# A change to a kernel

A Trainium2 kernel in raw Bass. Each change is traced through the code before it is run; then its result is given, and at the end why.

## The inputs

From the reference program:

~~~python
D_MODEL = 2048
BATCH = 1
SEQ = 512
DEPTH = 1
GRID_W = 64
ROPE_THETA = 10000.0
Q_BLOCK = 128
RMS_EPS = 1e-6
MLA_HEADS = 8
MLA_Q_RANK = 512
MLA_KV_RANK = 256
MLA_NOPE_DIM = 128
MLA_ROPE_DIM = 64
MLA_V_DIM = 128
GQA_HEADS = 8
GQA_KV_HEADS = 2
GQA_HEAD_DIM = 128
GQA_GROUP = GQA_HEADS // GQA_KV_HEADS
N_EXPERTS = 16
EC_CAPACITY = 2
EXPERT_FF = 1024
IN_WIDTHS = (
    MLA_Q_RANK,
    MLA_KV_RANK,
    MLA_ROPE_DIM,
    GQA_HEADS * GQA_HEAD_DIM,
    GQA_KV_HEADS * GQA_HEAD_DIM,
    GQA_KV_HEADS * GQA_HEAD_DIM,
    D_MODEL,
    D_MODEL,
)
IN_COLS = sum(IN_WIDTHS)
IN_SPLITS = tuple(int(s) for s in np.cumsum(IN_WIDTHS)[:-1])
kernel_name = "hybrid_mla_gqa_axial_ec_moe_encoder"
_drawn_inputs = setup_inputs
def setup_inputs(seed: int = 0) -> dict:
    key = jax.random.key(seed)
    ks = jax.random.split(key, 24)
    f32 = jnp.float32
    L = DEPTH
    def w(k, shape, fan_in):
        return jax.random.normal(k, shape, f32) * (fan_in ** -0.5)
    def gain(k, shape):
        return 1.0 + 0.02 * jax.random.normal(k, shape, f32)
    return {
        "x": jax.random.normal(ks[0], (BATCH, SEQ, D_MODEL), f32),
        "c": jax.random.normal(ks[1], (BATCH, D_MODEL), f32),
        "w_ada": w(ks[2], (L, D_MODEL, 6 * D_MODEL), D_MODEL),
        "b_ada": 0.02 * jax.random.normal(ks[3], (L, 6 * D_MODEL), f32),
        "g_mix": gain(ks[4], (L, D_MODEL)),
        "w_in": w(ks[5], (L, D_MODEL, IN_COLS), D_MODEL),
        "g_cq": gain(ks[6], (L, MLA_Q_RANK)),
        "g_ckv": gain(ks[7], (L, MLA_KV_RANK)),
        "w_uq": w(ks[8], (L, MLA_Q_RANK, MLA_HEADS * (MLA_NOPE_DIM + MLA_ROPE_DIM)), MLA_Q_RANK),
        "w_ukv": w(ks[9], (L, MLA_KV_RANK, MLA_HEADS * (MLA_NOPE_DIM + MLA_V_DIM)), MLA_KV_RANK),
        "g_qn": gain(ks[10], (L, GQA_HEAD_DIM)),
        "g_kn": gain(ks[11], (L, GQA_HEAD_DIM)),
        "w_br_a": w(ks[12], (L, MLA_HEADS * MLA_V_DIM, D_MODEL), MLA_HEADS * MLA_V_DIM),
        "w_br_b": w(ks[13], (L, GQA_HEADS * GQA_HEAD_DIM, D_MODEL), GQA_HEADS * GQA_HEAD_DIM),
        "w_out": w(ks[14], (L, D_MODEL, D_MODEL), D_MODEL),
        "g_ffn": gain(ks[15], (L, D_MODEL)),
        "w_router": w(ks[16], (L, D_MODEL, N_EXPERTS), D_MODEL),
        "w_e_gate": w(ks[17], (L, N_EXPERTS, D_MODEL, EXPERT_FF), D_MODEL),
        "w_e_up": w(ks[18], (L, N_EXPERTS, D_MODEL, EXPERT_FF), D_MODEL),
        "w_e_down": w(ks[19], (L, N_EXPERTS, EXPERT_FF, D_MODEL), EXPERT_FF),
        "g_final": gain(ks[20], (D_MODEL,)),
    }
def setup_inputs(seed=0):
    import zlib
    import numpy as np
    out = dict(_drawn_inputs(seed))
    spreads = {}
    factors = {'g_mix': 6.085,
     'g_cq': 8.0,
     'g_ckv': 8.0,
     'g_qn': 8.0,
     'g_kn': 7.905,
     'g_ffn': 2.917,
     'g_final': 2.875}
    for name, (base, spread) in spreads.items():
        noise = np.random.default_rng([zlib.crc32(name.encode()), seed]).standard_normal(out[name].shape)
        drawn = base * np.exp(spread * noise) if base else spread * noise
        out[name] = __import__('jax').numpy.asarray(drawn.astype(out[name].dtype))
    for name, factor in factors.items():
        out[name] = (out[name] * factor).astype(out[name].dtype)
    return out
~~~

## The kernel

This version passes the check below. Parts that the changes do not touch are left out, as marked.

~~~python
import math
from contextlib import ExitStack
import numpy as np
import concourse.bass as bass
from concourse import mybir
P = 128
D = 2048
S = 512
T = S // P
KD = D // P
QR, KVR, ROPE, DH = 512, 256, 64, 128
HM, HG, KVG = 8, 8, 2
LAT = QR + KVR + ROPE
GQ = (HG + 2 * KVG) * DH
NE, FF = 16, 1024
CAP = 2 * S // NE
W = 512
# ... lines 18 to 38 left out
PAIRS = NE // 2
ROWS = 2
KG = KD // ROWS
DJ = ROWS // 2
# ... lines 43 to 49 stand in the diff
    def tables(pos):
        a = pos.astype(np.float32)[:, None] * freqs[None, :]
        return np.cos(a).astype(np.float32), np.sin(a).astype(np.float32)
    t = np.arange(S)
    c1, s1 = tables(t)
    cr, sr = tables(t // 64)
    cc, sc = tables(t % 64)
# ... lines 57 to 70 stand in the diff
                  consts, sig_gates, out):
    F32, F32R = mybir.dt.float32, mybir.dt.float32r
    ALU, ACT, AX = mybir.AluOpType, mybir.ActivationFunctionType, mybir.AxisListType
# ... lines 74 to 90 left out
    with ctx:
        KB = 1024
# ... lines 93 to 101 left out
        def at(region, offset, name, shape, dt=F32):
            size = 4 * math.prod(shape[1:])
            assert offset + size <= sizes[region], (name, offset, size)
            return nc.alloc_sbuf_tensor_at(name, shape, dt, offset=base[region] + offset)
# ... lines 106 to 108 left out
        ada_tile = at("ada", 0, "ada_tile", [P, NADA, ADA_W])
        ada_acc = at("ada", 16 * KB, "ada_acc", [P, ADA_W])
        sil32 = at("ada", 16 * KB, "sil32", [P, KD, 32])
        zeros = at("ada", 18 * KB, "zeros", [P, W])
# ... lines 113 to 115 left out
        wq = at("ada", 0, "wq", [P, 2, 4, 256])
        wkv = at("ada", 8 * KB, "wkv", [P, 2, 2, 256])
        q_stage = at("ada", 0, "q_stage", [P, T, DH])
        k_stage = at("ada", 2 * KB, "k_stage", [P, T, DH])
        cqT = at("ada", 12 * KB, "cqT", [P, 4, S])
        gt_row = at("ada", 0, "gt_row", [P, D])
        sel = at("ada", 8 * KB, "sel", [P, T, 2, CAP])
# ... lines 123 to 128 stand in the diff
        hT_lo = at("A", 32 * KB, "hT_lo", [P, KD, S], F32R)
        oT_hi = at("A", 0, "oT_hi", [P, KD, S], F32R)
        oT_lo = at("A", 32 * KB, "oT_lo", [P, KD, S], F32R)
        mT_hi = at("A", 0, "mT_hi", [P, KD, S], F32R)
        mT_lo = at("A", 32 * KB, "mT_lo", [P, KD, S], F32R)
        xgT = at("A", 0, "xgT", [P, KD, 2, CAP])
        heT = at("A", 8 * KB, "heT", [P, 8, P])
        sg = at("A", 12 * KB, "sg", [P, 2, W])
        y32 = [at("A", (16 + 2 * i) * KB, f"y32_{i}", [P, W]) for i in range(4)]
# ... lines 138 to 149 stand in the diff
        res = [at("A", 8 * i * KB, f"res{i}", [P, D]) for i in (0, 1, 6, 7)]
        x_sb = at("B", 0, "x_sb", [P, T, D])
        zc = at("B", 0, "zc", [P, T, LAT])
        zg = at("B", 13 * KB, "zg", [P, T, GQ])
        mT = at("B", 0, "mT", [P, KD, S])
        x1 = at("B", 5 * KB, "x1", [P, T, D])
        probs1 = at("B", 0, "probs1", [P, T, S])
        xT = at("C", 0, "xT", [P, KD, S])
# ... lines 158 to 166 left out
        rope_gc = at("C", 22 * KB, "rope_gc", [P, T, 2, 32])
        rope_gs = at("C", 23 * KB, "rope_gs", [P, T, 2, 32])
# ... lines 169 to 190 left out
        def small(name, shape, dt=F32):
            o = small_at[0]
            small_at[0] += (4 * math.prod(shape[1:]) + 31) // 32 * 32
            return at("small", o, name, shape, dt)
        ident = small("ident", [P, P])
        iota = small("iota", [P, 64])
        qtab = small("qtab", [P, S])
        ones = small("ones", [P, P])
        modcol = small("modcol", [P, 96])
        bcol = small("bcol", [P, 96])
        pcol = small("pcol", [P, 54])
        siluc = small("siluc", [P, 16])
        a1 = small("a1", [P, KD])
        ssq = small("ssq", [P, 16])
        rstd = small("rstd", [P, 16])
        unused = small("unused", [P, 1])
        ssq2 = small("ssq2", [P, T, 4])
        zssq = small("zssq", [P, 16, T])
        zr = small("zr", [P, 16, T])
# ... lines 210 to 221 stand in the diff
        bank = [ctx.enter_context(nc.psum_tensor(f"bank{i}", [P, W], F32)) for i in range(8)]
        def sem(name):
            return ctx.enter_context(nc.semaphore(name))
# ... lines 225 to 251 left out
        nmx_seq, rinv_seq = sem("nmx_seq"), sem("rinv_seq")
        pT_done, pT_ready, pv_done, o_hi, o_lo = sem("pT_done"), sem("pT_ready"), sem("pv_done"), sem("o_hi"), sem("o_lo")
# ... lines 254 to 265 stand in the diff
        gather_done, xg_ready, sgm_ready, silu_ready, he_ready = (
            sem("gather_done"), sem("xg_ready"), sem("sgm_ready"), sem("silu_ready"), sem("he_ready"))
# ... lines 268 to 279 left out
        def _(sp):
            def load_chunk(n, c, src):
                sp.wait_ge(lo_ready, n + 1)
                width = src.shape[2]
                sp.dma_start(stage[:, c % NSTAGE, :, 0:width], src).then_inc(stage_full[c % NSTAGE], 16)
# ... lines 285 to 287 left out
            for row, n, src in ((32, 16, c[0]), (0, 16, g_mix[0]), (16, 16, g_ffn[0]), (48, 4, g_cq[0]), (52, 2, g_ckv[0])):
                sp.dma_start(prow[row:row + n, :], src.rearrange("(k p) -> k p", p=P)).then_inc(rows_in, 16)
# ... lines 290 to 292 left out
            sp.dma_start(ident[:, :], consts[:, C_ID:C_FOLD]).then_inc(ident_in, 16)
            for t in range(T):
                sp.dma_start(x_sb[:, t, :], x_v[:, t, :]).then_inc(x_in[t], 16)
            for dst, a, b in ((iota, C_IOTA, C_QTAB), (qtab, C_QTAB, C_KC)):
                sp.dma_start(dst[:, :], consts[:, a:b]).then_inc(consts_in, 16)
# ... lines 298 to 346 left out
            for c8 in range(8):
                load_gqa(24 + c8)
                half, u = c8 // 4, c8 % 4
                if c8 < NCOR:
                    sp.wait_ge(hT_lo_ready, 2 * KD)
# ... lines 352 to 390 left out
            sp.wait_ge(ada_done, NADA + KD * (ADA_BLOCKS - ADA_FIRST))
# ... lines 392 to 397 left out
            def load_gates(ab, j):
                sp.dma_start(sg_in[:, ab, :, :], sig_v[:, ds(KD * ab + 4 * j, 4), :]).then_inc(sg_full[ab], 16)
# ... lines 400 to 411 left out
                sp.wait_ge(acc_free, G_BR + 8 * j + 4)
                load_gates(1, j)
# ... lines 414 to 419 stand in the diff
            with sp.Fori(1, 4) as j:
                for c8 in range(8):
                    load_chunk(N_OUT + 8 * j + c8, c8, w_out_v[:, 2 * c8:2 * c8 + 2, ds(W * j, W)])
            def load_expert_chunk(p, c, last_pair):
                stage_of, g, e = c // (2 * KG), c % (2 * KG) // 2, c % 2
                slot = e_slot[c % NSLOT]
                if stage_of == 2 and last_pair:
                    half, m = g // (KG // 2), g % (KG // 2)
                    dst, src = slot[:, :, :], w_down_half_v[m, 2 * p + e, :, :, half * 2 * W:(half + 1) * 2 * W]
                else:
                    src = (w_gate_v, w_up_v, w_down_v)[stage_of][g][:, ds(2 * p + e, 1), :]
                    dst = slot[:, :, :].rearrange("p j n -> p (j n)").unsqueeze(1)
                sp.dma_start(dst, src).then_inc(e_full[c % NSLOT], 16)
            for cc in range(NSLOT):
# ... lines 434 to 437 left out
                elif cc == 11:
                    sp.wait_ge(lsub_ready, 1)
# ... lines 440 to 457 left out
        def _(pe):
            mm = nc.tensor.matmul
            pe.sem_inc(chunk_used, NSPLIT)
# ... lines 461 to 479 left out
            def dense_block(n0, g0, chunks, k0, act_hi, act_lo, weights_stationary, ready=None, ready_from=0, before=None, free_from=None):
                for cc in range(chunks):
# ... lines 482 to 487 left out
                    for b in range(4):
# ... lines 489 to 491 left out
                        for i, (a, w) in enumerate(passes):
                            if b == 0 and i == 2:
                                pe.wait_ge(lo_ready, n0 + cc + 1 + NSTAGE)
                            for kk in range(2):
                                first = cc == 0 and i == 0 and kk == 0
# ... lines 497 to 531 left out
            def latent_chunk(n, between):
# ... lines 533 to 536 left out
                for b in range(4):
# ... lines 538 to 545 left out
                    for i, (a, w) in enumerate([(hT_hi, w_hi), (hT_lo, w_hi), (hT_hi, w_lo)]):
                        if b == 0 and i == 2:
                            pe.wait_ge(lo_ready, N_Z + n + 1 + NSTAGE)
                        for kk in range(2):
                            first = cc == 0 and i == 0 and kk == 0 and not (second and b != 2)
# ... lines 551 to 604 left out
            for i in range(7):
                if i >= 4:
                    pe.wait_ge(pro_ready, i - 3)
                for t in range(T):
                    src = kr2[:, t, :] if i == 6 else zc[:, t, i * P:(i + 1) * P]
# ... lines 610 to 631 left out
            def scores_mla(H):
                for qb in range(4):
# ... lines 634 to 637 left out
                    mm(bank[qb][:, :], qn[:, qb * P:(qb + 1) * P], kn[:, :], start=False, stop=True).then_inc(s_done, 1)
            def attend(Hp, b):
                pe.wait_ge(p_ready, Hp + 1)
                def times_v(kt):
# ... lines 642 to 644 left out
                    mm(bank[4][:, :], v_sb[:, b, kt, :], pT[:, kt % 2, :], start=kt == 0, stop=kt == 3).then_inc(pv_done, 1)
# ... lines 646 to 674 left out
            with pe.Fori(0, 2) as n:
                for g in range(4):
# ... lines 677 to 685 left out
                    for qb in range(4):
                        pe.wait_ge(exp_done, 4 * H + qb + 1)
                        mm(bank[qb][:, :], qn[:, qb * P:(qb + 1) * P], kn[:, :], start=True, stop=True).then_inc(s_done, 1)
# ... lines 689 to 693 left out
            def gate_row(q, diag):
                pe.wait_ge(diag_ready, q + 1)
                mm(bank[5][:, :], ones[:, :], diag[:, :, :], start=True, stop=True).then_inc(row_done, 1)
# ... lines 697 to 700 left out
                dense_block(N_BR + 4 + 8 * j, G_BR + 4 + 8 * j, 4, 8, oT_hi, oT_lo, True)
            def transpose_x1(jb, i):
# ... lines 703 to 709 stand in the diff
                    last = nc.tensor.transpose(bank[4 + i % 2][:, t * P:(t + 1) * P], x1_rows[:, k // ROWS, :, k % ROWS], ident[:, :])
# ... lines 711 to 719 stand in the diff
                        transpose_x1(jb, cc - 2)
                    if cc >= 4:
                        logits(jb, cc - 4)
# ... lines 723 to 729 stand in the diff
            dense_block(N_OUT + 8, G_OUT + 4, 8, 0, mT_hi, mT_lo, False, before=route_beside(0))
            pe.wait_ge(shift_ready, 1)
            mm(bank[7][:, 64:64 + NE], shiftT[:, :], ident[0:NE, 0:NE], start=True, stop=True).then_inc(shift_done, 1)
            for j in (2, 3):
                dense_block(N_OUT + 8 * j, G_OUT + 4 * j, 8, 0, mT_hi, mT_lo, False, before=route_beside(j - 1))
            for i in range(6):
                if i < 4:
# ... lines 737 to 758 stand in the diff
                        last = mm(bank[b][:, i * P:(i + 1) * P], xn[:, t, (4 * u + i) * P:(4 * u + i + 1) * P],
                                  sel[:, t, :, :], start=t == 0, stop=t == T - 1)
                last.then_inc(gather_done, 1)
            def scatter(p, jd):
                pe.wait_ge(ylo_ready, 4 * p + jd + 1)
                for t in range(T):
                    if jd > 0:
                        pe.wait_ge(scat_added, 16 * p + 4 * (jd - 1) + t + 1)
                    mm(bank[4 + t][:, :], selT[:, t * P:(t + 1) * P], y_hi[jd % 2][:, :], start=True, stop=False)
                    mm(bank[4 + t][:, :], selT[:, t * P:(t + 1) * P], y_lo[jd][:, :], start=False, stop=True)\
# ... lines 769 to 799 left out
            def pe_pair(p, first, last_pair):
                for g in range(KG):
                    k_end = ROWS * (g + 1)
                    if first:
# ... lines 804 to 806 left out
                            pe.wait_ge(xg_ready, ROWS * g // 4 + 1)
                    elif g == 0:
# ... lines 809 to 816 stand in the diff
                    if g == 0 and not first:
                        pe.wait_ge(y32_ready, 4 * p)
                    up_chunks(p, 2 * KG + 2 * g, 2, g)
                    if ROWS * (g + 1) == 4:
                        if first:
# ... lines 822 to 824 left out
                        for t in range(T):
                            last = nc.tensor.transpose(bank[4][:, t * P:(t + 1) * P], sel[:, t, :, :], ident[:, :])
# ... lines 827 to 846 left out
                if not last_pair:
                    for g in range(KG):
                        down_chunks(p, 4 * KG + 2 * g, g)
                        if DJ * (g + 1) in (4, 6):
                            u = DJ * (g + 1) // 2
                            pe.wait_ge(xg_ready, 4 * p + 3 + u)
                            gather(2 + u, u)
                else:
# ... lines 855 to 857 left out
                            if half == 1 and ROWS * (m + 1) == 4:
                                scatter(p, 0)
# ... lines 860 to 867 stand in the diff
            pe_pair(PAIRS - 1, False, True)
            for jd in (2, 3):
                scatter(PAIRS - 1, jd)
        @block.scalar
        def _(act):
            A = nc.scalar.activation
            def hi(n, c, width=W):
                act.wait_ge(stage_full[c % NSTAGE], 2 * (n - c % NSTAGE) + 16)
                act.wait_ge(chunk_used, n + 1)
                A(w_hi[:, c % NSPLIT, :, 0:width], stage[:, c % NSTAGE, :, 0:width], ACT.Copy).then_inc(hi_ready, 1)
            def load_table(function):
                A(unused[:, :], ones[:, 0:1], function)
            act.sem_inc(acc_free, 4)
            act.sem_inc(exp_done, 4)
            act.sem_inc(v_ready, 1)
            act.wait_ge(cols_ready, 2)
            A(siluc[:, :], pcol[:, 32:48], ACT.Sigmoid).then_inc(sigc_ready, 1)
            def transposed_x(t):
                for i in range(2):
                    act.wait_ge(xT_done, 4 * t + i + 1)
                    A(xT[:, 4 * i:4 * i + 4, t * P:(t + 1) * P], bank[i][:, :].rearrange("p (k q) -> p k q", k=4), ACT.Copy).then_inc(xT_act, 1)
            for t in range(T):
# ... lines 890 to 892 left out
                A(junk[:, :], x_sb[:, t, :], ACT.Square, accum_out=ssq[:, t:t + 1]).then_inc(act_seq, 1)
# ... lines 894 to 898 left out
            def scaled_hi(q):
# ... lines 900 to 903 left out
                for k in range(4 * q, 4 * q + 4):
                    A(hT_hi[:, k, :], xT[:, k, :], ACT.Copy, scale=a1[:, k:k + 1]).then_inc(hT_hi_ready, 1)
            def shifted_hi(k):
                act.wait_ge(ada_col_ready, 2 + k // 8)
                act.wait_ge(hT_lo_ready, k + 1)
                A(xT[:, k, :], xT[:, k, :], ACT.Identity, scale=a1[:, k:k + 1], bias=modcol[:, k:k + 1]).then_inc(h32_ready, 1)
                act.wait_ge(h32_ready, k + 1)
                act.wait_ge(chunk_used, N_Z + k // 2 * 2 + 2 + NSPLIT)
                A(hT_hi[:, k, :], xT[:, k, :], ACT.Copy).then_inc(hT_hi_ready, 1)
# ... lines 913 to 923 left out
            for b in range(4):
                wait_bank(act, 0, b, N_Z + 15)
                A(zc[:, b, 0:QR], bank[b][:, :], ACT.Copy).then_inc(acc_free, 1)
# ... lines 927 to 930 left out
            for b in range(3):
                A(zc[:, b, QR:LAT], bank[4 + b][:, 0:KVW], ACT.Copy).then_inc(acc_free, 1)
            A(zc[:, 3, QR:QR + W - KVW], bank[4][:, KVW:W], ACT.Copy)
            A(zc[:, 3, QR + W - KVW:LAT], bank[5][:, KVW:2 * KVW + KVW - W], ACT.Copy).then_inc(acc_free, 1)
            shifted_hi(2)
            shifted_hi(3)
            def latent_squares(col, size, stat, first):
                for t in range(T):
                    act.wait_ge(act_seq, first + t)
                    A(zjunk[:, 0:size], zc[:, t, col:col + size], ACT.Square, accum_out=zssq[:, stat, t:t + 1]).then_inc(act_seq, 1)
            for j in range(3):
# ... lines 942 to 957 left out
                for b in range(4):
                    act.wait_ge(acc_free, G_Z + 8 + 4 * j + b + 5)
                    for i in range(4):
                        act.wait_ge(act_seq, (4, 20, 44)[j] + 4 * b + i)
                        A(zjunk[:, 0:P], zg[:, b, W * j + P * i:W * j + P * (i + 1)], ACT.Square,
                          accum_out=zssq[:, 4 * j + i, b:b + 1]).then_inc(act_seq, 1)
# ... lines 964 to 983 left out
            def head_inputs_mla(H, b):
# ... lines 985 to 987 left out
                A(v_sb[:, b, :, :], bank[5][:, :].rearrange("p (t d) -> p t d", t=T), ACT.Copy).then_inc(v_ready, 1)
                act.wait_ge(kn_done, H + 1)
                A(kn[:, :], bank[4][:, :], ACT.Copy).then_inc(kn_ready, 1)
            def exponentials(H, b, scale):
                for qb in range(4):
                    act.wait_ge(nmax_ready, 4 * H + qb + 1)
                    A(probs[b][:, qb, :], bank[qb][:, :], ACT.Exp, bias=nmax[:, b, 4 + qb:5 + qb], scale=scale,
                      accum_out=rsum[:, b, qb:qb + 1]).then_inc(exp_done, 1)
            def output_hi(Hp):
                act.wait_ge(pv_done, 4 * Hp + 6)
                A(oT_hi[:, ds(Hp, 1), :], bank[4][:, :].unsqueeze(1), ACT.Copy).then_inc(o_hi, 1)
# ... lines 999 to 1006 left out
            def query(H):
                act.wait_ge(qn_done, H + 1)
                A(qn[:, :], bank[5][:, :], ACT.Copy).then_inc(qn_ready, 1)
# ... lines 1010 to 1024 left out
            with act.Fori(0, 2) as n:
                for g in range(4):
                    H = 4 * n + g + HM
                    if g == 0:
                        act.wait_ge(kn_done, n + HM + 1)
                        A(kn[:, :], bank[4][:, :], ACT.Copy).then_inc(kn_ready, 1)
# ... lines 1031 to 1035 left out
            def merged_hi(tiles, n):
                act.wait_ge(chunk_used, n + NSPLIT)
                for k in tiles:
                    act.wait_ge(mT_ready, k + 1)
                    A(mT_hi[:, k, :], mT[:, k, :], ACT.Copy).then_inc(m_hi, 1)
# ... lines 1041 to 1054 left out
            def square_out(j, t):
                act.wait_ge(x1_ready, 4 * j + t + 1)
                if not isinstance(j, int) or j + t > 0:
                    act.wait_ge(sq2_seq, 4 * j + t)
                A(junk3[:, :], x1[:, t, ds(W * j, W)], ACT.Square, accum_out=ssq2[:, t, ds(j, 1)]).then_inc(sq2_seq, 1)
# ... lines 1060 to 1066 left out
                    if cc >= 4:
                        square_out(j, cc - 4)
# ... lines 1069 to 1074 stand in the diff
                A(xn[:, t, :].rearrange("q (k j p) -> q k j p", j=ROWS, p=P), x1[:, t, :].rearrange("q (k p j) -> q k j p", p=P, j=ROWS),
                  ACT.Copy, scale=rstd[:, 12 + t:13 + t]).then_inc(xn2_ready, 1)
            load_table(ACT.Exp)
            act.wait_ge(lsub_ready, 1)
            A(aff[:, :, 0:NE], slots[:, :, 0:NE], ACT.Exp).then_inc(lexp_ready, 1)
# ... lines 1080 to 1083 left out
            for q in range(4):
                act.wait_ge(row_done, 5 + q)
                A(gt_row[:, q * W:(q + 1) * W], bank[q][:, :], ACT.Copy).then_inc(row_ready, 1)
# ... lines 1087 to 1093 left out
            def y_round(p, jd):
# ... lines 1095 to 1097 left out
                A(y_hi[jd % 2][:, :], y32[jd][:, :], ACT.Copy).then_inc(yhi_ready, 1)
            def final_squares(jd):
                for t in range(T):
                    act.wait_ge(scat_added, 16 * (PAIRS - 1) + 4 * jd + t + 1)
                    act.wait_ge(sq2_seq, 16 + 4 * jd + t)
                    A(junk3[:, :], x1[:, t, jd * W:(jd + 1) * W], ACT.Square, accum_out=ssq2[:, t, jd:jd + 1]).then_inc(sq2_seq, 1)
            def act_pair(p, first, last_pair):
# ... lines 1105 to 1114 left out
                A(selT[:, :], bank[4][:, :], ACT.Copy).then_inc(selT_ready, 1)
# ... lines 1116 to 1140 left out
        def _(dve):
            V = nc.vector
            seq = [0]
            def link(ins):
                seq[0] += 1
                ins.then_inc(dve_seq, 1)
                dve.wait_ge(dve_seq, seq[0])
# ... lines 1148 to 1151 left out
            dve.sem_inc(lo_ready, NSTAGE)
            dve.sem_inc(ada_done, NADA)
            dve.sem_inc(ada_col_done, 1)
            dve.sem_inc(ada_col_ready, 1)
            dve.sem_inc(o_lo, 2)
            dve.sem_inc(pT_ready, 2)
            dve.sem_inc(pv_done, 2)
            for s in sig_out:
                dve.sem_inc(s, 16)
# ... lines 1161 to 1167 stand in the diff
            V.tensor_copy(bcol[:, :], bank[5][:, 64:160]).then_inc(cols_ready, 1)
            dve.wait_ge(cols_ready, 2)
            ffn_cols = bank[5][:, 160:160 + 3 * KD].rearrange("p (j s k) -> p s k j", j=ROWS, s=3)
# ... lines 1171 to 1176 left out
            V.tensor_copy(sil32[:, :, 0:1], siluc[:, :].unsqueeze(2)).then_inc(siluc_ready, 1)
# ... lines 1178 to 1189 left out
            def shift_steps(n):
                for _ in range(n):
# ... lines 1192 to 1197 left out
                    else:
                        dve.wait_ge(sh_done, m)
                        V.scalar_tensor_tensor(sh_acc[half][:, :], sh_tile[:, m % 4, :], siluc[:, k:k + 1], sh_acc[half][:, :],
                                               ALU.mult, ALU.add).then_inc(sh_done, 1)
            shift_count = [0]
            def ada_step(k, r):
# ... lines 1204 to 1208 left out
                else:
                    dve.wait_ge(ada_done, m + NADA)
                    V.scalar_tensor_tensor(ada_acc[:, :], ada_tile[:, k % NADA, :], siluc[:, k:k + 1], ada_acc[:, :],
                                           ALU.mult, ALU.add).then_inc(ada_done, 1)
            def ada_finish(i, r):
                dve.wait_ge(ada_col_done, i + 2)
                V.tensor_tensor(modcol[:, ds(8 * r, 8)], bank[7][:, 0:8], bcol[:, ds(8 * r, 8)], ALU.add).then_inc(ada_col_ready, 1)
# ... lines 1216 to 1218 left out
            def scale_quarter(q):
# ... lines 1220 to 1222 left out
                V.tensor_tensor(a1[:, k:k + 4], modcol[:, 16 + k:20 + k], pcol[:, k:k + 4], ALU.mult).then_inc(a1_ready, 1)
# ... lines 1224 to 1229 left out
            def shifted_lo(first, end):
                for k in range(first, end):
                    dve.wait_ge(hT_hi_ready, KD + k + 1)
# ... lines 1233 to 1315 left out
            for i in range(7):
                dve.wait_ge(pro_done, i + 1)
                src = bank[4 + i % 4][:, :]
# ... lines 1319 to 1371 left out
            def gate_diag(col, dst):
                V.tensor_tensor(dst[:, :, :], ident[:, :].unsqueeze(1).broadcast_to([P, 4, P]),
                                modcol[:, ds(col, 4)].unsqueeze(2).broadcast_to([P, 4, P]), ALU.mult).then_inc(diag_ready, 1)
# ... lines 1375 to 1380 left out
            def branch_block(j, last_block):
                gate_diag(32 + 4 * j, diag0)
                for half in range(2):
# ... lines 1384 to 1393 left out
                    for b in range(4):
# ... lines 1395 to 1400 left out
                        else:
                            V.tensor_tensor(m_tmp[:, :].unsqueeze(1), prod, gate, ALU.mult).then_inc(acc_free, 1)
                            dve.wait_ge(acc_free, g0 + b + 5)
                            V.tensor_tensor(m_b, m_b, m_tmp[:, :].unsqueeze(1), ALU.add).then_inc(mT_ready, 1)
# ... lines 1405 to 1418 left out
            def add_out(j, n_next):
                for b in range(4):
# ... lines 1421 to 1423 left out
                    V.tensor_tensor(x1[:, b, ds(W * j, W)], x1[:, b, ds(W * j, W)], m_tmp[:, :], ALU.add).then_inc(x1_ready, 1)
# ... lines 1425 to 1427 left out
            def scale_x1(jb, i):
                k = 4 * jb + i
# ... lines 1430 to 1436 stand in the diff
                    if 3 <= cc < 7:
                        scale_x1(j - 1, cc - 3)
# ... lines 1439 to 1444 stand in the diff
            add_out(1, N_OUT + 16)
            out_block(2)
# ... lines 1447 to 1453 stand in the diff
            dve.wait_ge(shift_done, 2)
            V.tensor_copy(shift_row[:, :], bank[7][:, 64:64 + NE]).then_inc(shift_ready, 1)
            dve.wait_ge(std2_ready, 2)
# ... lines 1457 to 1466 stand in the diff
            V.tensor_tensor(slots[:, :, 0:NE], slots[:, :, 0:NE], lmx[:, 0:4].unsqueeze(2).broadcast_to([P, T, NE]),
                            ALU.subtract).then_inc(lsub_ready, 1)
            dve.wait_ge(lexp_ready, 1)
            link(V.tensor_reduce(lmx[:, 4:8], aff[:, :, 0:NE], AX.X, ALU.add))
            link(V.reciprocal(lmx[:, 0:4], lmx[:, 4:8]))
# ... lines 1472 to 1496 stand in the diff
                                           slots[:, t, ds(2 * p, 2)].unsqueeze(2).broadcast_to([P, 2, CAP]), ALU.is_equal)
# ... lines 1498 to 1506 left out
            def add_scattered(p, jd):
                for t in range(T):
                    dve.wait_ge(scat_done, 16 * p + 4 * jd + t + 1)
                    V.tensor_tensor(x1[:, t, jd * W:(jd + 1) * W], x1[:, t, jd * W:(jd + 1) * W], bank[4 + t][:, :],
                                    ALU.add).then_inc(scat_added, 1)
# ... lines 1512 to 1556 left out
            dve.wait_ge(sq2_seq, 32)
            V.tensor_reduce(ssq[:, 8:12], ssq2[:, :, :], AX.X, ALU.add).then_inc(std3_ready, 1)
# ... lines 1559 to 1565 left out
        def _(pool):
            G = nc.gpsimd
            seq = [0]
            def link(ins):
                seq[0] += 1
                ins.then_inc(pool_seq, 1)
                pool.wait_ge(pool_seq, seq[0])
# ... lines 1573 to 1579 stand in the diff
                pool.dma_start(dst, src.rearrange("p (t h f) -> p t h f", t=T, h=2)).then_inc(tab_in, 16)
            for h in range(HG + KVG):
# ... lines 1582 to 1594 left out
            for o in (0, 64):
                G.tensor_tensor(kr2[:, :, o:o + 32], ta, tb, ALU.subtract)
                ins = G.tensor_tensor(kr2[:, :, o + 32:o + 64], tc_, td, ALU.add)
            link(ins)
            NH = HG + KVG
            for t in range(T):
# ... lines 1601 to 1612 left out
                ins = G.tensor_tensor(x2_, r_c[:, :, :, :], r_d[:, :, :, :], ALU.add)
# ... lines 1614 to 1659 left out
~~~

## The check

Each version is built for the chip and then run in the instruction-level simulator with its race detector on. The run must end, and the outputs must be finite and agree with the reference within bounds. A version can fail by a data race, a semaphore race, a deadlock, NaN or inf, wrong values, a read of memory that it has not written, or a refusal by the build. The simulator fills memory that was never written with NaN and refuses most reads of bytes that still belong to an earlier tile.

## Change 1, to the kernel above

~~~diff
--- before.py
+++ after.py
@@ -43,7 +43,7 @@
 EC, NSLOT = 6 * KG, 24 // ROWS
 USES = EC // NSLOT
 C_ID, C_FOLD, C_IOTA, C_QTAB = 0, 128, 192, 256
-C_KC, C_KS, C_GC, C_GS, C_END = 768, 896, 1024, 1280, 1536
+C_KC, C_KS, C_GC, C_GS, C_TRI, C_END = 768, 896, 1024, 1280, 1536, 1664
 def shape_constants():
     half = ROPE // 2
     freqs = (np.float32(10000.0) ** (-np.arange(half, dtype=np.float32) / np.float32(half))).astype(np.float32)
@@ -57,14 +57,15 @@
     k = np.zeros((P, C_END), np.float32)
     k[:, C_ID:C_ID + P] = np.eye(P)
     k[:, C_FOLD:C_FOLD + 64] = np.concatenate([np.eye(64), np.eye(64)])
-    k[:, C_IOTA:C_IOTA + 64] = np.arange(64)[None, :]
+    k[:, C_IOTA:C_IOTA + 64] = np.arange(1, 65)[None, :]
+    k[:, C_TRI:C_END] = np.triu(np.ones((P, P)))
     k[:, C_QTAB:C_QTAB + S] = np.concatenate([c1.T, c1.T, -s1.T, s1.T])
     def by_tile(a):
         return a.reshape(T, P, -1).transpose(1, 0, 2).reshape(P, -1)
     k[:, C_KC:C_KS] = by_tile(c1)
     k[:, C_KS:C_GC] = by_tile(s1)
     k[:, C_GC:C_GS] = by_tile(np.concatenate([cr, cc], 1))
-    k[:, C_GS:C_END] = by_tile(np.concatenate([sr, sc], 1))
+    k[:, C_GS:C_TRI] = by_tile(np.concatenate([sr, sc], 1))
     return k
 def encoder_block(nc, x, c, w_ada, b_ada, g_mix, w_in, g_cq, g_ckv, w_uq, w_ukv, g_qn, g_kn,
                   w_br_a, w_br_b, w_out, g_ffn, w_router, w_e_gate, w_e_up, w_e_down, g_final,
@@ -123,6 +124,10 @@
         selT = at("ada", 10 * KB, "selT", [P, S], F32R)
         h2T = at("ada", 12 * KB, "h2T", [P, 2, S])
         w_rt = at("ada", 16 * KB, "w_rt", [P, KD, NE])
+        tri = at("ada", 10 * KB, "tri", [P, P])
+        over = at("ada", 10 * KB + 512, "over", [P, T, 2, NE])
+        limits = at("ada", 11 * KB, "limits", [NE, 2, P])
+        w_rta = at("ada", 18 * KB, "w_rta", [P, KD, NE])
         shiftT = at("ada", 17 * KB, "shiftT", [NE, P])
         shift_row = at("ada", 17 * KB + 512, "shift_row", [P, NE])
         hT_hi = at("A", 0, "hT_hi", [P, KD, S], F32R)
@@ -138,12 +143,15 @@
         y_lo = [at("A", (16 + 2 * i) * KB, f"y_lo_{i}", [P, W], F32R) for i in range(4)]
         y_hi = [at("A", (24 + 2 * i) * KB, f"y_hi_{i}", [P, W], F32R) for i in range(2)]
         diag1 = [at("A", (16 + 2 * i) * KB, f"diag1_{i}", [P, 4, P]) for i in range(4)]
-        affT = at("A", 0, "affT", [NE, S])
-        work = at("A", 2 * KB, "work", [NE, 2, S])
-        gt_m = at("A", 6 * KB, "gt_m", [NE, S])
-        eq_m = at("A", 8 * KB, "eq_m", [NE, S])
-        rank = at("A", 10 * KB, "rank", [NE, S])
-        slotT = at("A", 12 * KB, "slotT", [NE, S])
+        affT = at("A", 0, "affT", [64, S // 2])
+        work = at("A", KB, "work", [64, 2, S // 2])
+        top = at("A", 3 * KB, "top", [64, CAP])
+        top_rev = at("A", 3 * KB + 256, "top_rev", [32, CAP])
+        top_all = at("A", 3 * KB + 512, "top_all", [32, CAP])
+        top_le = at("A", 3 * KB + 768, "top_le", [32, CAP])
+        keep = at("A", 4 * KB, "keep", [P, T, NE])
+        place = at("A", 4 * KB + 256, "place", [P, T, NE])
+        room = at("A", 4 * KB + 512, "room", [P, NE])
         e_slot = [at("ring", 8 * i * KB, f"e_slot{i}", [P, ROWS, 2 * W]) for i in range(6)]
         e_slot += [at("AB", (29 + 8 * i) * KB, f"e_slot{6 + i}", [P, ROWS, 2 * W]) for i in range(5)]
         e_slot += [at("ada", 12 * KB, "e_slot11", [P, ROWS, 2 * W])]
@@ -210,12 +218,12 @@
         eps_c = small("eps_c", [P, 1])
         nmax = small("nmax", [P, 2, 8])
         rsum = small("rsum", [P, 2, 8])
-        aff = small("aff", [P, T, NE + 2])
+        aff = small("aff", [P, T, 2 * NE])
+        zcol = small("zcol", [P, T * NE])
         slots = small("slots", [P, T, NE + 2])
         lmx = small("lmx", [P, 8])
         val = small("val", [P, 1])
-        m8 = small("m8", [NE, 8])
-        cnt = small("cnt", [NE, 2])
+        limit = small("limit", [32, 2])
         prow = at("B", 32 * KB, "prow", [54, P])
         brow = at("B", 32 * KB + 512, "brow", [96, P])
         ffn_rows = at("B", 33 * KB, "ffn_rows", [3 * KG, P, ROWS])
@@ -254,12 +262,12 @@
         sg_full = [sem("sg_full0"), sem("sg_full1")]
         diag_ready, row_done, row_ready = sem("diag_ready"), sem("row_done"), sem("row_ready")
         mT_ready, m_hi, m_lo, x1_in, x1_ready = sem("mT_ready"), sem("m_hi"), sem("m_lo"), sem("x1_in"), sem("x1_ready")
-        sq2_seq, shift_done, shift_ready, lgT_ready, lg_done = (
-            sem("sq2_seq"), sem("shift_done"), sem("shift_ready"), sem("lgT_ready"), sem("lg_done"))
+        sq2_seq, shift_done, shift_ready, wrta_ready, h2T_act = (
+            sem("sq2_seq"), sem("shift_done"), sem("shift_ready"), sem("wrta_ready"), sem("h2T_act"))
+        choice_ready, choice_done = sem("choice_ready"), sem("choice_done")
         wr_in, std2_ready, rstd2_ready, xn2_ready = sem("wr_in"), sem("std2_ready"), sem("rstd2_ready"), sem("xn2_ready")
         h2T_done, h2T_ready, logit_done = sem("h2T_done"), sem("h2T_ready"), sem("logit_done")
-        lsub_ready, lexp_ready, aff_ready, affT_done, slotT_ready, slots_done = (
-            sem("lsub_ready"), sem("lexp_ready"), sem("aff_ready"), sem("affT_done"), sem("slotT_ready"), sem("slots_done"))
+        lsub_ready, lexp_ready, aff_ready, affT_done = sem("lsub_ready"), sem("lexp_ready"), sem("aff_ready"), sem("affT_done")
         e_full = [sem(f"e_full{i}") for i in range(NSLOT)]
         e_used = sem("e_used")
         sel_ready, selT_done, selT_ready, val_done, val_ready = sem("sel_ready"), sem("selT_done"), sem("selT_ready"), sem("val_done"), sem("val_ready")
@@ -414,6 +422,7 @@
             for c8 in range(8):
                 load_chunk(N_OUT + c8, c8, w_out_v[:, 2 * c8:2 * c8 + 2, 0:W])
             sp.dma_start(w_rt[:, :, :].rearrange("p (k j) n -> p k j n", j=ROWS), w_router_v).then_inc(wr_in, 16)
+            sp.dma_start(tri[:, :], consts[:, C_TRI:C_END]).then_inc(wr_in, 16)
             for t in range(T):
                 sp.wait_ge(m_lo, min(KD, 4 * t + 7))
                 sp.dma_start(x1[:, t, :], x_v[:, t, :]).then_inc(x1_in, 16)
@@ -703,7 +712,11 @@
                 k = 4 * jb + i
                 if i == 0:
                     pe.wait_ge(x1_ready, 4 * jb + 4)
-                if k >= 2:
+                if k == 14:
+                    pe.wait_ge(h2T_act, 1)
+                elif k == 15:
+                    pe.wait_ge(h2T_ready, 13)
+                elif k >= 2:
                     pe.wait_ge(h2T_ready, k - 1)
                 for t in range(T):
                     x1_rows = x1[:, t, :].rearrange("q (k p j) -> q k p j", p=P, j=ROWS)
@@ -711,9 +724,19 @@
                 last.then_inc(h2T_done, 1)
             def logits(jb, i):
                 k = 4 * jb + i
-                pe.wait_ge(h2T_ready, k + 1)
-                mm(bank[6][0:NE, :], w_rt[:, k, :], h2T[:, i % 2, :], start=k == 0, stop=k == KD - 1)\
-                    .then_inc(logit_done, 1)
+                if k == 0:
+                    pe.wait_ge(wrta_ready, 1)
+                    mm(bank[6][:, 0:T * NE], ident[:, :], zcol[:, :], start=True, stop=False)
+                if jb < 3:
+                    pe.wait_ge(h2T_ready, k + 1)
+                elif i % 2 == 0:
+                    pe.wait_ge(h2T_act, i // 2 + 1)
+                else:
+                    pe.wait_ge(h2T_ready, 13 + i // 2)
+                for t in range(T):
+                    last = mm(bank[6][:, t * NE:(t + 1) * NE], h2T[:, i % 2, t * P:(t + 1) * P], w_rta[:, k, :],
+                              start=False, stop=k == KD - 1 and t == T - 1)
+                last.then_inc(logit_done, 1)
             def route_beside(jb):
                 def before(cc):
                     if 2 <= cc < 6:
@@ -723,7 +746,7 @@
                 return before
             dense_block(N_OUT, G_OUT, 8, 0, mT_hi, mT_lo, False, ready=m_lo)
             pe.wait_ge(row_ready, 4)
-            pe.wait_ge(wr_in, 16)
+            pe.wait_ge(wr_in, 32)
             for k in range(KD):
                 last = mm(bank[7][0:NE, 0:1], w_rt[:, k, :], modcol[:, 48 + k:49 + k], start=k == 0, stop=k == KD - 1)
             last.then_inc(shift_done, 1)
@@ -737,22 +760,28 @@
                     transpose_x1(3, i)
                 if i >= 2:
                     logits(3, i - 2)
-            pe.wait_ge(lgT_ready, 1)
-            for t in range(T):
-                last = nc.tensor.transpose(bank[7][:, t * NE:(t + 1) * NE], work[:, 0, t * P:(t + 1) * P], ident[0:NE, 0:NE])
-            last.then_inc(lg_done, 1)
+            def keep_warm(n):
+                for _ in range(n):
+                    mm(bank[6][:, :], ones[:, :], diag1[0][:, :, :], start=True, stop=True)
             pe.wait_ge(aff_ready, 1)
-            for t in range(T):
-                last = nc.tensor.transpose(bank[4][0:NE, t * P:(t + 1) * P], aff[:, t, 0:NE], ident[:, :])
+            for i in range(2):
+                last = nc.tensor.transpose(bank[4][0:64, i * P:(i + 1) * P], aff[:, 2 * i:2 * i + 2, :], ident[:, :])
             last.then_inc(affT_done, 1)
             pe.wait_ge(acc_free, G_EXP + 4)
             for q in range(4):
                 pe.wait_ge(diag_ready, 5 + q)
                 mm(bank[q][:, :], ones[:, :], diag1[q][:, :, :], start=True, stop=True).then_inc(row_done, 1)
-            pe.wait_ge(slotT_ready, 1)
-            for t in range(T):
-                last = nc.tensor.transpose(bank[5][:, t * NE:(t + 1) * NE], slotT[:, t * P:(t + 1) * P], ident[0:NE, 0:NE])
-            last.then_inc(slots_done, 1)
+            pe.wait_ge(choice_ready, 1)
+            keep_warm(2)
+            for i in range(2):
+                pe.wait_ge(choice_ready, i + 2)
+                nc.tensor.transpose(bank[5 + 2 * i][:, 0:NE], limits[:, i, :], ident[0:NE, 0:NE]).then_inc(choice_done, 1)
+            pe.wait_ge(choice_ready, 5)
+            mm(bank[4][:, 0:P], tri[:, :], over[:, :, :, :], start=True, stop=False)
+            for n in range(1, T):
+                last = mm(bank[4][:, 2 * NE * n:P], ones[:, :], over[:, 0:T - n, :, :], start=False, stop=n == T - 1)
+            last.then_inc(choice_done, 1)
+            keep_warm(2)
             def gather(b, u):
                 for i in range(4):
                     for t in range(T):
@@ -809,8 +838,9 @@
                         pe.wait_ge(y32_ready, 4 * p - 2)
                         pe.wait_ge(xg_ready, 4 * p + 4)
                     up_chunks(p, 2 * g, 0, g)
-                    if first and k_end in (4, 8):
-                        gather(5 + k_end // 4, 1 + k_end // 4)
+                    if first and k_end in (2, 4, 8):
+                        u = (2, 4, 8).index(k_end) + 1
+                        gather(4 + u, u)
                     if not first and k_end % 4 == 0:
                         scatter(p - 1, k_end // 4 - 1)
                 for g in range(KG):
@@ -860,8 +890,7 @@
                     scatter(p, 1)
             pe.wait_ge(sel_ready, 1)
             pe.wait_ge(xn2_ready, T)
-            for u in range(2):
-                gather(4 + u, u)
+            gather(4, 0)
             pe_pair(0, True, False)
             with pe.Fori(1, PAIRS - 1) as p:
                 pe_pair(p, False, False)
@@ -1069,6 +1098,10 @@
             load_table(ACT.Sqrt)
             for t in range(T):
                 square_out(3, t)
+            for i in (0, 2):
+                act.wait_ge(h2T_done, 13 + i)
+                act.wait_ge(logit_done, 11 + i)
+                A(h2T[:, 0, :], bank[4][:, :], ACT.Copy).then_inc(h2T_act, 1)
             act.wait_ge(std2_ready, 1)
             A(rstd[:, 8:12], ssq[:, 4:8], ACT.Sqrt, bias=eps_c[:, :], scale=1.0 / D).then_inc(std2_ready, 1)
             def normalised(t):
@@ -1161,7 +1194,8 @@
             V.memset(ones[:, :], 1.0)
             V.memset(sil32[:, :, :], 0.0)
             V.memset(zeros[:, :], 0.0)
-            V.memset(aff[:, :, NE:NE + 2], 0.0)
+            V.memset(aff[:, :, NE:2 * NE], 0.0)
+            V.memset(zcol[:, :], 0.0)
             V.memset(eps_c[:, :], EPS)
             dve.wait_ge(cols_done, 1)
             V.tensor_copy(pcol[:, :], bank[5][:, 0:54]).then_inc(cols_ready, 1)
@@ -1430,7 +1464,7 @@
                 dve.wait_ge(h2T_done, k + 1)
                 if k >= 2:
                     dve.wait_ge(logit_done, k - 1)
-                V.tensor_scalar(h2T[:, i % 2, :], bank[4 + i % 2][:, :], a1[:, k:k + 1], None, ALU.mult).then_inc(h2T_ready, 1)
+                V.tensor_copy(h2T[:, i % 2, :], bank[4 + i % 2][:, :]).then_inc(h2T_ready, 1)
             def out_block(j):
                 for cc in range(1, 8):
                     lo(N_OUT + 8 * j + cc, cc)
@@ -1439,6 +1473,8 @@
             dve.wait_ge(x1_in, 16 * T)
             add_out(0, N_OUT + 8)
             link(V.scalar_tensor_tensor(a1[:, :], modcol[:, 64:80], 1.0, pcol[:, 16:32], ALU.add, ALU.mult))
+            dve.wait_ge(wr_in, 32)
+            V.tensor_tensor(w_rta[:, :, :], w_rt[:, :, :], a1[:, :].unsqueeze(2).broadcast_to([P, KD, NE]), ALU.mult).then_inc(wrta_ready, 1)
             out_block(1)
             dve.wait_ge(shift_done, 1)
             V.tensor_scalar(shiftT[:, :], ones[0:NE, :], bank[7][0:NE, 0:1], None, ALU.mult).then_inc(shift_ready, 1)
@@ -1447,7 +1483,7 @@
             add_out(2, N_OUT + 24)
             out_block(3)
             add_out(3, None)
-            for i in range(4):
+            for i in (1, 3):
                 scale_x1(3, i)
             dve.wait_ge(sq2_seq, 16)
             V.tensor_reduce(ssq[:, 4:8], ssq2[:, :, :], AX.X, ALU.add).then_inc(std2_ready, 1)
@@ -1457,10 +1493,8 @@
             link(V.reciprocal(rstd[:, 12:16], rstd[:, 8:12]))
             dve.sem_inc(rstd2_ready, 1)
             dve.wait_ge(logit_done, KD)
-            V.tensor_copy(work[:, 0, :], bank[6][0:NE, :]).then_inc(lgT_ready, 1)
-            dve.wait_ge(lg_done, 1)
             dve.wait_ge(shift_ready, 2)
-            link(V.tensor_tensor(slots[:, :, 0:NE], bank[7][:, 0:T * NE].rearrange("p (t e) -> p t e", t=T),
+            link(V.tensor_tensor(slots[:, :, 0:NE], bank[6][:, 0:T * NE].rearrange("p (t e) -> p t e", t=T),
                                  rstd[:, 12:16].unsqueeze(2).broadcast_to([P, T, NE]), ALU.mult))
             link(V.tensor_tensor(slots[:, :, 0:NE], slots[:, :, 0:NE], shift_row[:, :].unsqueeze(1).broadcast_to([P, T, NE]), ALU.add))
             link(V.tensor_reduce(lmx[:, 0:4], slots[:, :, 0:NE], AX.X, ALU.max))
@@ -1472,25 +1506,38 @@
             V.tensor_tensor(aff[:, :, 0:NE], aff[:, :, 0:NE], lmx[:, 0:4].unsqueeze(2).broadcast_to([P, T, NE]),
                             ALU.mult).then_inc(aff_ready, 1)
             dve.wait_ge(affT_done, 1)
-            link(V.tensor_copy(affT[:, :], bank[4][0:NE, :]))
+            link(V.tensor_copy(affT[:, :], bank[4][0:64, 0:S // 2]))
             src = affT[:, :]
             for i in range(CAP // 8):
-                link(V.max(m8[:, :], src))
+                link(V.max(top[:, 8 * i:8 * i + 8], src))
                 if i < CAP // 8 - 1:
-                    link(V.match_replace(work[:, i % 2, :], m8[:, :], src, -1.0))
+                    link(V.match_replace(work[:, i % 2, :], top[:, 8 * i:8 * i + 8], src, -1.0))
                     src = work[:, i % 2, :]
-            link(V.tensor_scalar(gt_m[:, :], affT[:, :], m8[:, 7:8], 0.0, ALU.is_gt, ALU.add, accum_out=cnt[:, 0:1]))
-            link(V.tensor_scalar(cnt[:, 1:2], cnt[:, 0:1], -1.0, float(CAP), ALU.mult, ALU.add))
-            link(V.tensor_scalar(eq_m[:, :], affT[:, :], m8[:, 7:8], None, ALU.is_equal))
-            link(V.tensor_tensor_scan(rank[:, :], eq_m[:, :], eq_m[:, :], 0.0, ALU.add, ALU.bypass))
-            link(V.scalar_tensor_tensor(eq_m[:, :], rank[:, :], cnt[:, 1:2], eq_m[:, :], ALU.is_le, ALU.mult))
-            link(V.tensor_tensor(gt_m[:, :], gt_m[:, :], eq_m[:, :], ALU.add))
-            link(V.tensor_tensor_scan(rank[:, :], gt_m[:, :], gt_m[:, :], 0.0, ALU.add, ALU.bypass))
-            link(V.tensor_tensor(rank[:, :], rank[:, :], gt_m[:, :], ALU.mult))
-            V.tensor_scalar(slotT[:, :], rank[:, :], -1.0, None, ALU.add).then_inc(slotT_ready, 1)
+                if i == 2:
+                    dve.sem_inc(choice_ready, 1)
+            link(V.tensor_copy(top_rev[:, :], top[32:64, ::-1]))
+            link(V.tensor_tensor(top_all[:, :], top[0:32, :], top_rev[:, :], ALU.max))
+            link(V.tensor_reduce(limit[:, 0:1], top_all[:, :], AX.X, ALU.min))
+            V.tensor_scalar(limits[:, 0, :], ones[0:NE, :], limit[0:NE, 0:1], None, ALU.mult).then_inc(choice_ready, 1)
+            link(V.tensor_scalar(top_le[:, :], top_all[:, :], limit[:, 0:1], 0.0, ALU.is_le, ALU.add, accum_out=limit[:, 1:2]))
+            V.tensor_scalar(limits[:, 1, :], ones[0:NE, :], limit[0:NE, 1:2], None, ALU.mult).then_inc(choice_ready, 1)
+            scores = aff[:, :, 0:NE]
+            least = bank[5][:, 0:NE].unsqueeze(1).broadcast_to([P, T, NE])
+            free = room[:, :].unsqueeze(1).broadcast_to([P, T, NE])
+            ranks = bank[4][:, 0:P].rearrange("p (t s e) -> p t s e", t=T, s=2)
+            dve.wait_ge(choice_done, 1)
+            V.tensor_tensor(over[:, :, 0, :], scores, least, ALU.is_gt).then_inc(choice_ready, 1)
+            V.tensor_tensor(over[:, :, 1, :], scores, least, ALU.is_equal).then_inc(choice_ready, 1)
+            dve.wait_ge(choice_done, 2)
+            link(V.tensor_copy(room[:, :], bank[7][:, 0:NE]))
             V.memset(slots[:, :, NE:NE + 2], -1.0)
-            dve.wait_ge(slots_done, 1)
-            link(V.tensor_copy(slots[:, :, 0:NE], bank[5][:, 0:T * NE].rearrange("p (t e) -> p t e", t=T)))
+            dve.wait_ge(choice_done, 3)
+            V.tensor_tensor(keep[:, :, :], ranks[:, :, 1, :], free, ALU.is_le)
+            link(V.tensor_tensor(place[:, :, :], ranks[:, :, 1, :], free, ALU.min))
+            V.tensor_tensor(keep[:, :, :], keep[:, :, :], over[:, :, 1, :], ALU.mult)
+            link(V.tensor_tensor(place[:, :, :], ranks[:, :, 0, :], place[:, :, :], ALU.add))
+            link(V.tensor_tensor(keep[:, :, :], keep[:, :, :], over[:, :, 0, :], ALU.add))
+            link(V.tensor_tensor(slots[:, :, 0:NE], place[:, :, :], keep[:, :, :], ALU.mult))
             def select(p):
                 for t in range(T):
                     last = V.tensor_tensor(sel[:, t, :, :], iota[:, :].unsqueeze(1).broadcast_to([P, 2, CAP]),
@@ -1573,7 +1620,7 @@
             pool.wait_ge(cols_done, 1)
             pool.wait_ge(zr_ready, 1)
             loads = [(rope_kc[:, :, :], consts[:, C_KC:C_KS]), (rope_ks[:, :, :], consts[:, C_KS:C_GC]),
-                     (rope_gc[:, :, :, :], consts[:, C_GC:C_GS]), (rope_gs[:, :, :, :], consts[:, C_GS:C_END])]
+                     (rope_gc[:, :, :, :], consts[:, C_GC:C_GS]), (rope_gs[:, :, :, :], consts[:, C_GS:C_TRI])]
             for dst, src in loads[:2]:
                 pool.dma_start(dst, src.rearrange("p (t f) -> p t f", t=T)).then_inc(tab_in, 16)
             for dst, src in loads[2:]:
~~~

### Trace

1. The diff, in order.
 - Constants: `C_TRI` 1536..1664 added, iota becomes 1..64, `C_GS` ends at `C_TRI`.
 - `ada`: new `tri`, `over`, `limits`, `w_rta`. `A`: the selection tiles are replaced. `small`: `aff` widens, `zcol` and `limit` come, `m8` and `cnt` go.
 - Semaphores: `lgT_ready`, `lg_done`, `slotT_ready`, `slots_done` go; `wrta_ready`, `h2T_act`, `choice_ready`, `choice_done` come.
 - SP: `tri` load on `wr_in`.
 - PE: transpose and logit waits, logits in bank 6 as [128, 64], selection on banks 4, 5, 7, `keep_warm` on bank 6, `gather` moved.
 - ACT: copies of h2T tiles 12 and 14. DVE: memsets, `w_rta`, `scale_x1`, the whole selection. Pool: end of the rope table.

2. Space in `ada`. `tri` is 512 bytes at 10 KB, `over` 4·2·16·4 = 512 up to 11 KB, `limits` 1 KB up to 12 KB, where `h2T` starts. `w_rt` 16–17 KB, `shiftT` and `shift_row` below 18 KB, `w_rta` 18–19 KB. No live overlap among these. `selT` (10–12 KB) is written after PE transposes `sel`, later than the `tri` matmul and later than DVE's reads of `over`. `e_slot11` (12–20 KB) waits for `lsub_ready`, which follows `logit_done` 16 and so the last read of `w_rta`. `wkv` and `cqT` died with the MLA heads. Lines 113–115 are left out and may name other `ada` tiles; nothing printed shows one alive here.

3. Space in `small`. The printed allocations sum to 6048 bytes before; `aff` adds 224, `zcol` 256, and `m8`+`cnt` to `limit` saves 32: 6496. The region's size stands in left-out lines, so the assert in `at` cannot be decided. This stays a residual risk.

4. `wr_in`. Two loads of 16 each; PE and DVE wait for 32, the full sum, as the Trainium skill's DMA page demands of a shared count. Can DVE's wait at `w_rta` hang? SP issues both loads before the `x1` loads, and DVE has already passed `x1_in`. No.

5. Logits. `ident` times `zcol` with `start=True` clears bank 6's bits and writes 64 zero columns. `zcol` is memset at DVE's start, and `wrta_ready` comes from DVE later. Each k then adds into columns 16t..16t+15 with `start=False`; the bits are set, so it accumulates. This is what the PSUM page of the Trainium skill asks: one `first_mm` per bank group. Value: h2T is now raw x1 transposed and a1 moved into `w_rta`; the shift still uses unscaled `w_rt`. Same product. DVE reads bank 6 after `logit_done` 16.

6. Do the h2T counts fit? DVE makes k = 0..11, 13, 15, so `h2T_ready` is 12, 13, 14 at k = 11, 13, 15; ACT makes k = 12 and 14, `h2T_act` 1 and 2.
 - Transpose 12 waits 11 (k=10 read from bank 4), 13 waits 12, 14 waits `h2T_act` 1, 15 waits 13. Each matches the earlier reader of its bank.
 - Logits 12..15 wait act 1, ready 13, act 2, ready 14.
 - ACT for k=12 waits `logit_done` 11, for k=14 waits 13; DVE k=13 waits 12, k=15 waits 14. Each is the last reader of the slot.
 - Order for PE: T12, T13, T14, L12, T15, L13, L14, L15. T14 needs ACT's copy of 12, which needs only T12 and L10. DVE 15 needs L13, which comes after T15. There is no cycle. `square_out(3, t)` before ACT's copies needs only `x1_ready`.

7. Score transposes. `aff[:, 2i:2i+2, :]` is [128, 2, 32], giving 64 rows: expert e of tiles 0 and 2 on row e, of tiles 1 and 3 on row 32+e; columns 16..31 are memset zeros. Bank 4's last ACT read precedes logits, then `aff_ready`. `top` takes eight rounds of 8, all linked, `work` alternating halves. For two descending lists of 64, max(a[i], b[63-i]) is the top 64 of the union; `top_rev` is the reversal, by a copy from start partition 32 to 0. The pairwise max then has both inputs at partition 0, so the two-quadrant hazard does not arise. The Trainium skill lists step -1 for VectorE; the builder's acceptance of a reversed slice is not shown.

8. `choice_ready` is 1 from `sem_inc` at i=2, then 2, 3 from `limits`, 4, 5 from `over`. PE waits 1, 2, 3, 5. All increments come from DVE, each behind the preceding link or queue order. `choice_done`: bank 5, bank 7, then bank 4. DVE waits 1 before bank 5, 2 before `room`, 3 before `ranks`. Does each side wait on the other? over needs done 1, which needs ready 2; the ranks need ready 5. No cycle.

9. Arithmetic. `triu` as stationary gives out[m] = sum over k ≤ m, an inclusive prefix. n=1 adds tiles 0..2 into columns 32..127, n=2 tiles 0..1 into 64..127, n=3 tile 0 into 96..127. Bits were set by the starting matmul, so all add. `limit[:,1]` counts entries of the top 64 at the limit, the room for ties. A kept token's place is greater-count plus min(ties, room): unique, 1..64. Dropped tokens get 0, which the new iota never equals; padding is -1.

10. DVE order. The first `keep` write has no link, but `place` behind it is linked; ACT/DVE queues are strict FIFO by the Trainium skill, so that wait covers the earlier write. The same holds for the `keep` product before the linked `place` add. PSUM operands: one per instruction throughout (`least`, `ranks`). `slots` is overwritten after `lexp_ready`, so ACT's read is done.

11. `keep_warm` writes bank 6 after `choice_ready` 1, beyond DVE's logit read; `diag1[0]` was waited for through `diag_ready`. Nobody reads that result. Bank 6 next takes gather u=2 with a fresh start.

12. Moved gathers. u=0 before the pair; u=1 after g=0, u=2 after g=1, u=3 after g=3. Consumers need u=1 at g=2, u=2 at g=4, u=3 at g=6 by `ROWS * g // 4 + 1`. Each gather precedes its wait. `xgT` overlaps `keep` and `room`, but any copy follows `sel_ready`.

13. Forecast. Riskiest new access is ACT's write of h2T slot 0 beside DVE's, closed by `act.wait_ge(logit_done, 11 + i)`. The remaining doubt lies in the unseen size of `small`, unseen `ada` tiles, and the reversed slice. No printed line leads to a fault; a pass is expected.

Verdict before the run: it passes the check (chance of passing: 77 in 100).

### Result

The version passed the check. It also gave the right result on a Trainium2 chip.

## Why change 1 passed

A near version failed with a data race:

~~~text
PsumBankConflict: PSUM bank conflict (core 0): PE WRITE(bank5) and the earlier DVE READ(bank5) both use PSUM bank 5, partitions 0-31, and nothing orders them: the earlier instruction is DVE instruction #817 and engine PE is only synchronized with DVE instructions through #815.
Prior Instruction I-10244 : DVE TensorTensor out=[dt.float32@over_71_set+16:[[128, 128], [32, 4], [1, 16]]] in=[dt.float32@aff_181_set:[[128, 128], [32, 4], [1, 16]], dt.float32@bank5_set:[[512, 128], [0, 4], [1, 16]]] op=AluOpType.is_equal  update:S[choice_ready]++1
[cut]
~~~

From that version to this one:

~~~diff
--- before.py
+++ after.py
@@ -776,5 +776,5 @@
             for i in range(2):
                 pe.wait_ge(choice_ready, i + 2)
-                nc.tensor.transpose(bank[5][:, i * NE:(i + 1) * NE], limits[:, i, :], ident[0:NE, 0:NE]).then_inc(choice_done, 1)
+                nc.tensor.transpose(bank[5 + 2 * i][:, 0:NE], limits[:, i, :], ident[0:NE, 0:NE]).then_inc(choice_done, 1)
             pe.wait_ge(choice_ready, 5)
             mm(bank[4][:, 0:P], tri[:, :], over[:, :, :, :], start=True, stop=False)
@@ -1530,5 +1530,5 @@
             V.tensor_tensor(over[:, :, 1, :], scores, least, ALU.is_equal).then_inc(choice_ready, 1)
             dve.wait_ge(choice_done, 2)
-            link(V.tensor_copy(room[:, :], bank[5][:, NE:2 * NE]))
+            link(V.tensor_copy(room[:, :], bank[7][:, 0:NE]))
             V.memset(slots[:, :, NE:NE + 2], -1.0)
             dve.wait_ge(choice_done, 3)
~~~

The place that could most easily have broken is the pair of transposes sharing banks with DVE's reads. The second transpose passes `pe.wait_ge(choice_ready, i + 2)` at 3, which `limits[:, 1, :]` gives. DVE afterwards reads `least`, in bank 5, in the `is_gt` and `is_equal` instructions, which bring `choice_ready` to 4 and 5. Nothing makes the second transpose wait for these reads.

This version puts that transpose elsewhere: `bank[5 + 2 * i][:, 0:NE]` is bank 7 for i = 1, and `room` is copied from `bank[7][:, 0:NE]`.

The near version wrote `bank[5][:, i * NE:(i + 1) * NE]`. Its columns 16 to 31 differ from the 0 to 15 that DVE reads, but the message reports a bank conflict: a PE write against DVE's `is_equal` read, instruction #817, with PE synchronized only through #815. The rule, in the message and the Trainium skill's PSUM page, goes by bank and 32-partition quadrant, not by address.

Bank 7 is free then. DVE's earlier copy into `shift_row` precedes `choice_ready` 3 in DVE's order, and `room` waits for `choice_done` 2. `pe.wait_ge(choice_ready, 5)` puts the rank matmuls behind DVE's two reads of bank 5; the gathers, which write bank 7 again, come after `pe.wait_ge(sel_ready, 1)`, and `sel` is made from `slots`, after `room`. The skill page gives a collision as a chip error too; the near version on a chip: not run.

The trace in hindsight. The forecast was right. Step 8 lists the increments and waits that decide it and places the outputs in "bank 5, bank 7", but it asks only about a deadlock. It never says that bank 7 is what keeps the second transpose off DVE's `least` reads, and step 13 names the h2T slot as riskiest instead.

Step 6 is false in "needs only `x1_ready`": `square_out` also waits `sq2_seq`, 12 to 15 for j = 3, though ACT's own earlier squares raise it.

Steps 2, 3 and 12 rest partly on left-out lines. The result settles the doubts about the size of `small` and the reversed slice. Step 10 infers completion from FIFO order.

To carry over. When PE writes a second result beside one DVE still reads, compare PE's wait with the increments of the reads themselves. Disjoint columns of one PSUM bank and quadrant do not separate two engines.
